# A change to a kernel

A Trainium2 kernel in Tile. Each change is traced through the code before it is run; then its result is given, and at the end why.

## The inputs

From the reference program:

~~~python
D_MODEL = 1024
BATCH = 1
SEQ = 1024
DEPTH = 1
DN_HEADS = 4
DN_HEAD_DIM = 128
DN_WIDTH = DN_HEADS * DN_HEAD_DIM
DN_CONV = 5
DN_CHUNK = 64
N_DIR = 2
SWA_Q_HEADS = 8
SWA_KV_HEADS = 2
SWA_HEAD_DIM = 64
SWA_WIDTH = SWA_Q_HEADS * SWA_HEAD_DIM
SWA_KV_WIDTH = SWA_KV_HEADS * SWA_HEAD_DIM
WINDOW = 128
BLOCK = 128
ROPE_THETA = 10000.0
EPS = 1e-6
MIX_WIDTH = DN_WIDTH + SWA_WIDTH
SPLITS = (DN_WIDTH, DN_WIDTH, DN_WIDTH, DN_WIDTH, N_DIR * DN_HEADS, N_DIR * DN_HEADS,
          SWA_WIDTH, SWA_KV_WIDTH, SWA_KV_WIDTH, SWA_WIDTH)
IN_WIDTH = 4 * DN_WIDTH + 2 * N_DIR * DN_HEADS + 2 * SWA_WIDTH + 2 * SWA_KV_WIDTH
GLA_HEADS = 4
GLA_DK = 64
GLA_DV = 128
GLA_GATE_RANK = 16
GLA_GATE_TAU = 16.0
GLA_CHUNK = 64
GLA_QK = GLA_HEADS * GLA_DK
GLA_V = GLA_HEADS * GLA_DV
ATTN_HEADS = 8
ATTN_HEAD_DIM = 64
ATTN_DIM = ATTN_HEADS * ATTN_HEAD_DIM
DILATED_PAIRS = ((128, 1), (512, 4), (2048, 16))
ATTN_BLOCK = 128
MIX_WIDTH_2 = GLA_V + ATTN_DIM
D_FF = 2816
N_MOD = 6
def setup_inputs(seed=0):
    out = dict(first_inputs(seed))
    for name, value in second_inputs(seed + 1).items():
        if name != "x":
            out[name + "_2"] = value
    return out
def setup_inputs(seed=0):
    import zlib
    import numpy as np
    out = dict(_drawn_inputs(seed))
    spreads = {}
    factors = {'norm_w': 4.099,
     'dn_out_norm_w': 6.542,
     'swa_q_norm_w': 8.0,
     'swa_k_norm_w': 8.0,
     'swa_sinks': 8.0,
     'norm1_g_2': 8.0,
     'gla_b_gate_2': 32.24,
     'gla_norm_g_2': 35.728,
     'q_norm_g_2': 33.474,
     'k_norm_g_2': 37.434,
     'norm2_g_2': 23.919,
     'conv_b_2': 26.539}
    for name, (base, spread) in spreads.items():
        noise = np.random.default_rng([zlib.crc32(name.encode()), seed]).standard_normal(out[name].shape)
        drawn = base * np.exp(spread * noise) if base else spread * noise
        out[name] = __import__('jax').numpy.asarray(drawn.astype(out[name].dtype))
    for name, factor in factors.items():
        out[name] = (out[name] * factor).astype(out[name].dtype)
    return out
~~~

## The kernel

This version passes the check below. Parts that the changes do not touch are left out, as marked.

~~~python
import re
import numpy as np
from contextlib import ExitStack
import concourse.bass as bass
import concourse.tile as tile
from concourse import mybir
from concourse._compat import with_exitstack
F32 = mybir.dt.float32
F32R = mybir.dt.float32r
BF16 = mybir.dt.bfloat16
I32 = mybir.dt.int32
U8 = mybir.dt.uint8
AF = mybir.ActivationFunctionType
ALU = mybir.AluOpType
AX = mybir.AxisListType
PSUM = bass.MemoryType.PSUM
DRAM = bass.MemoryType.DRAM
P = 128
S = 1024
H = 512
D = 1024
NK = 8
NB = 8
EPS = 1e-6
NEG = -1e30
DFF = 2816
NFF = DFF // P
BUFS_A = dict(wr=2, wh=6, wl=6, cv=4, acc=4, st=2, n1=4, n4=2, mb=1, tt=1, tmp=2)
BUFS_B = dict(qs=2, zs=2, ssb=6, pTs=3, yt=2, cmp=1, R=4, L=4, C=4, zt=2, ot=2, vn=2, S=4)
SWA_TAGS = ("qs", "zs", "ssb", "pTs", "yt")
SWA_RATE=0.6
ADA_A = 2
ADA_B = 2
NA = 48
BUFS_D = dict(vh=2, vl=1, tb=1, y=2, sp=2, qT=2, kT=2, ss=4, ph=2, pl=2, rd=1, yd=1)
BUFS_P = dict(wr=2, wh=8, wl=8, y=3, sq=1, st=2, gl=1)
BUFS_G = dict(e=4, sc=2, gv=2, gz=2, gj=1)
BUFS_F = dict(wr=2, wh=8, wl=8, u=1, xr=5)
ATT_P = 1.5
ATT_G = 1.0
G4 = [P, 4, P]
def bc(ap, n):
    return ap.unsqueeze(len(ap.shape)).to_broadcast(list(ap.shape) + [n])
def rep(ap, n):
    return ap.unsqueeze(1).to_broadcast([ap.shape[0], n] + list(ap.shape[1:]))
def run(g, n=None):
    while n is None or n > 0:
        if next(g, StopIteration) is StopIteration:
            return False
        n = n if n is None else n - 1
    return True
def merged(*gens):
    live = [iter(g) for g in gens]
    while live:
        for g in list(live):
            if not run(g, 1):
                live.remove(g)
            yield
def chained(*gens):
    for g in gens:
        yield from g
def merge(main, filler, ratio):
    due = 0.0
    for _ in main:
        due += ratio
        run(filler, int(due))
        due -= int(due)
@with_exitstack
def tile_two_blocks(ctx: ExitStack, tc: tile.TileContext, t, out, dbg=None, stop=None):
    nc = tc.nc
    dbg = dbg or {}
    V, A, G, T = nc.vector, nc.scalar, nc.gpsimd, nc.tensor
    dma = nc.sync.dma_start
    def pool(c, name, side=None, space=None):
        kw = dict(name=name, bufs=1)
        if side is not None:
            kw["side"] = side
        if space is not None:
            kw["space"] = space
        if space is not DRAM:
            kw["reuse_waits"] = "tile"
        return c.enter_context(tc.tile_pool(**kw))
# ... lines 83 to 86 left out
    def free(tag):
        if dbg or stop == "free":
            from concourse.tile import free_sbuf_bytes_per_partition as f
            print("FREE", tag, f(tc), [(p.name, p.current_size() // 128) for b, p in tc.pool_trace if b.op == "alloc" and not p._released])
    def dump(name, src):
        if name in dbg:
            dma(dbg[name], src)
    def dump_half(name, tiles):
        for h in range(2):
            if name in dbg:
                dma(dbg[name][:, h * H : (h + 1) * H], tiles[h])
    def load(pl, name, shape, src, dt=F32):
        tl = pl.tile(shape, dt, name=name, tag=name)
        dma(tl, src)
        return tl
    def scratch(name, shape):
        return dram.tile(shape, F32, name=name, tag=name)
    ident = load(cst, "ident", [P, P], t["ident"])
    ones = cst.tile([P, 1], F32, name="ones", tag="ones")
    V.memset(ones, 1.0)
    mods = cst.tile([P, 6, 8], F32, name="mods", tag="mods")
    silc = cst.tile([P, NK], F32, name="silc", tag="silc")
    def row(pl, name, n):
        return load(pl, name, [P, n], t[name].partition_broadcast(P))
    def rsqrt(dst, x, shape, tag, a=1.0, b=EPS):
        v = sm.tile(shape, F32, name=f"rv_{tag}", tag=f"rv_{tag}", bufs=2)
        ti = sm.tile(shape, I32, name=f"ri_{tag}", tag=f"ri_{tag}", bufs=2)
        u = sm.tile(shape, F32, name=f"ru_{tag}", tag=f"ru_{tag}", bufs=2)
        V.tensor_scalar(v, x, a, b, ALU.mult, ALU.add)
        V.tensor_scalar(ti, v.bitcast(I32), 1, None, ALU.logical_shift_right)
        V.tensor_scalar(dst.bitcast(I32), ti, -1.0, float(0x5F3759DF), ALU.mult, ALU.add)
        for _ in range(3):
            V.tensor_tensor(u, dst, dst, ALU.mult)
            V.scalar_tensor_tensor(u, u, -0.5, v, ALU.mult, ALU.mult)
            V.scalar_tensor_tensor(dst, u, 1.5, dst, ALU.add, ALU.mult)
        return v
    def hpage(name, dt=F32R, shape=None):
        return hp.tile(shape or [P, H], dt, name=name, tag="h", bufs=32)
    def split_to(src, name, hi=None, lo=None):
        hi = hpage(f"{name}h") if hi is None else hi
        lo = hpage(f"{name}l") if lo is None else lo
        A.activation(hi, src, AF.Copy)
        V.tensor_tensor(lo, src, hi.bitcast(F32), ALU.subtract)
        return hi, lo
    wctr = [0]
    def load_piece(page, src, shape):
        i = wctr[0]
        wctr[0] += 1
        raw, hi, lo = page("wr", f"wr{i}", shape), page("wh", f"wh{i}", shape, F32R), page("wl", f"wl{i}", shape, F32R)
        dma(raw, src)
        A.activation(hi, raw, AF.Copy)
        V.tensor_tensor(lo, raw, hi.bitcast(F32), ALU.subtract)
        return hi, lo
    def banks(c_, name, **bufs):
        pl = pool(c_, name, space=PSUM)
        return lambda tag, nm, shape=(P, H): pl.tile(list(shape), F32, name=nm, tag=tag, bufs=bufs[tag])
    def mm3(ps, ah, al, bh, bl, first, last):
        T.matmul(ps, ah, bh, start=first, stop=False)
        T.matmul(ps, ah, bl, start=False, stop=False)
        T.matmul(ps, al, bh, start=False, stop=last)
# ... lines 147 to 149 left out
            def steps(ws):
                for c in range(NB):
                    ps = pb("ps", f"{name}_{c}")
                    cols = slice((c % 4) * P, (c % 4 + 1) * P)
                    for k in range(NK):
                        hi, lo = src_[k][c // 4]
                        wh, wl = ws[k // 2]
                        mm3(ps[:, :n], hi[:, cols], lo[:, cols], wh[:, k % 2, :], wl[:, k % 2, :], k == 0, k == NK - 1)
                    evac(c, ps)
                    yield
# ... lines 160 to 162 left out
            def steps(ws):
                pss = []
                for h in range(2):
                    ps = pb("ps", f"{name}_{h}")
                    for k in range(NK):
                        wh, wl = ws[k // 4]
                        mm3(ps, wh[:, k % 4, :], wl[:, k % 4, :], src_[k][h][0], src_[k][h][1], k == 0, k == NK - 1)
                    pss.append(ps)
                    if h == 1:
                        evac(pss)
                    yield
            return loads, steps
        def project(jobs, ws):
            for i, (_, steps) in enumerate(jobs):
                nxt = [f() for f in jobs[i + 1][0]] if i + 1 < len(jobs) else None
                yield from steps(ws)
                ws = nxt
        return tm_job, fm_job, project
    def both(a, b):
        def steps(ws):
            n = len(a[0])
            s0, s1 = a[1](ws[:n]), b[1](ws[n:])
            for s_ in (s0, s1, s0, s1):
                for _ in range(4):
                    next(s_)
                    yield
            run(s0)
            run(s1)
        return a[0] + b[0], steps
    def fm_half(pp, w, hs, h, name, order=range(NK)):
        wh, wl = w
        ps = pp.tile([P, H], F32, name=name, tag="ps", bufs=8)
        for i, k in enumerate(order):
            mm3(ps, wh[:, k, :], wl[:, k, :], hs[k][h][0], hs[k][h][1], i == 0, i == NK - 1)
        return ps
    def norm_col(pb, accs, col, name):
        ps = pb(f"ssq_{name}", [P, 4])
        for c in range(4):
            for i, acc in enumerate(accs):
                T.matmul(ps[:, c : c + 1], acc[:, c * P : (c + 1) * P], ones, start=i == 0, stop=i == len(accs) - 1)
        rsqrt(col, ps, [P, 4], "n4", a=1.0 / D)
    def norm_row(pb, col, rows, name):
        ps = pb(f"rb_{name}")
        for c in range(4):
            cb = sm.tile([P, P], F32, name=f"cb_{name}{c}", tag="cb", bufs=2)
            V.tensor_copy(cb, col[:, c : c + 1].to_broadcast([P, P]))
            T.matmul(ps[:, c * P : (c + 1) * P], cb, ident, start=True, stop=True)
        A.activation(rows, ps, AF.Copy)
    def norm_half(pl, pp, acc, col, rows, name):
        pb = lambda nm, shape=(P, H): pp.tile(list(shape), F32, name=nm, tag="ps", bufs=8)
        norm_col(pb, acc, col, name)
        norm_row(pb, col, rows, name)
    def sq_sum(pl, accs, x, k, name):
        if k in (0, NK - 1):
            acc = pl.tile([P, H], F32, name=f"acc{name}{k}", tag="acc", bufs=4)
            accs.append(acc)
            A.activation(acc, x, AF.Square)
        else:
            sq = pl.tile([P, H], F32, name=f"sq_{name}{k}", tag="sq", bufs=2)
            A.activation(sq, x, AF.Square)
            G.tensor_tensor(accs[0], accs[0], sq, ALU.add)
    def out_proj(c_, wsrc, mix, resid, evac, gname, j, name, order, place):
        xp = pool(c_, f"x{name}", "right")
        wp = pool(c_, f"w{name}", "right")
        pp = pool(c_, f"pp{name}", space=PSUM)
        g = load(cst, gname, [P, NK], t[gname])
        gsc = cst.tile([P, NK], F32, name=f"gsc{name}", tag=f"gsc{name}")
        V.scalar_tensor_tensor(gsc, mods[:, j + 1, :], 1.0, g, ALU.add, ALU.mult)
        hs = [[None, None] for _ in range(NK)]
        tiles = {}
        for m in place:
            if m == "raw":
                raw0 = wp.tile([P, NK, P], F32, name=f"raw{name}0", tag="wr", bufs=2)
            else:
                tiles[m] = [wp.tile([P, NK, P], F32R, name=f"w{q}{name}{m}", tag=f"w{q}{m}") for q in "hl"]
        for h in range(2):
# ... lines 239 to 241 left out
            for m in range(NK):
                if h == 0:
                    wr = raw0 if m == 0 else wp.tile([P, NK, P], F32, name=f"raw{name}{m}", tag="wr", bufs=2)
# ... lines 245 to 248 left out
                xr = xp.tile([P, H], F32, name=f"xr{name}{h}{m}", tag="xr", bufs=12)
# ... lines 250 to 254 left out
            col = xp.tile([P, 4], F32, name=f"col{name}{h}", tag="col", bufs=2)
            rows = xp.tile([P, H], F32, name=f"rows{name}{h}", tag="rows", bufs=2)
# ... lines 257 to 265 left out
    def ada(page, pbank, js):
        for j in js:
            aac = page("aac", f"aac{j}")
            for k in range(NK):
                wa = page("wa", f"wa{j}_{k}") if k else aac
                dma(wa, t["w_ada_2"][j, k])
                A.activation(wa, wa, AF.Copy, scale=silc[:, k : k + 1])
                if k:
                    G.tensor_tensor(aac, aac, wa, ALU.add)
                yield
            ps = pbank(f"pada{j}", [P, 4])
            for i in range(4):
                T.matmul(ps[:, i : i + 1], aac[:, i * P : (i + 1) * P], ones, start=True, stop=True)
            md = mods[:, j // 2, 4 * (j % 2) : 4 * (j % 2) + 4]
            V.tensor_tensor(md, ps, md, ALU.add)
    zdram, szdram, kdram, vdram = (scratch(n, [S, 512]) for n in ("zdram", "szdram", "kdram", "vdram"))
    ydram = scratch("ydram", [512, S])
    qsdram = scratch("qsdram", [2, NB, P, 4 * P])
    mdram = scratch("mdram", [2, P * 2064])
    adram = scratch("adram", [NB, 2, P, 4 * P])
    cblk = scratch("cblk", [2, 2, P * 256])
    x1dram, x2dram = scratch("x1dram", [D, S]), scratch("x2dram", [D, S])
    mix = [[None, None] for _ in range(NK)]
    with ExitStack() as c1:
        pg = pool(c1, "pg1")
        pb = banks(c1, "ps1", ps=3, pt=3, pm=2)
        qk = [pg.tile([P, 2, S], F32, name=f"qk{h}", tag=f"qk{h}") for h in range(4)]
        def small(name, n, dt=F32):
            return pg.tile([P, NB, n], dt, name=name, tag=name)
# ... lines 295 to 299 left out
        rcol = pg.tile([P, NB], F32, name="rcol", tag="rcol")
        sv = pg.tile([P, NB, P], F32, name="sv", tag="sv")
        khh = [pg.tile([P, S], F32R, name=f"khh{g}", tag=f"khh{g}") for g in range(2)]
        klo = [pg.tile([64, S], F32R, name=f"klo{g}", tag=f"klo{g}") for g in range(2)]
        cw = pg.tile([P, 12, 5], F32, name="cw", tag="cw")
        smask = pg.tile([P, 3 * P], F32, name="smask", tag="smask")
        sinks = pg.tile([P, 8], F32, name="sinks", tag="sinks")
        tri = pg.tile([P, 4, P], F32, name="tri", tag="tri")
        trir = pg.tile([P, 2, P], F32R, name="trir", tag="trir")
        msk = pg.tile([P, 7, P], BF16, name="msk", tag="msk")
        onw = pg.tile([P, P], F32, name="onw", tag="onw")
        GT, LT, LE, GE = (tri[:, i, :] for i in range(4))
        GTr, LTr = trir[:, 0, :], trir[:, 1, :]
        groups = ([0, 7, 1, 6], [2, 5, 3, 4])
        def m_view(gi, ci):
            rows = mdram[gi].rearrange("(x r) -> x r", x=16)[4 * ci : 4 * ci + 4, : P * P]
            return rows.rearrange("h (p i) -> p h i", p=P)
        with ExitStack() as ca:
            ga = pool(ca, "ga", "right")
            rrow = ga.tile([P, S], F32, name="rrow", tag="rrow")
            def page(tag, name, shape=None, dt=F32):
                return ga.tile(shape or [P, H], dt, name=name, tag=tag, bufs=BUFS_A[tag])
# ... lines 322 to 325 left out
            def tables():
                for nm, scale in (("k", 1.0), ("q", 0.125)):
                    wr = page("st", f"nw{nm}", [P, P])
                    dma(wr, t[f"swa_{nm}_norm_w"].partition_broadcast(P))
                    for i in range(2):
                        tb = page("cv", f"tab{nm}{i}", [P, NB, 64])
                        dma(tb, t["rope"][:, i])
                        if scale == 1.0:
                            G.tensor_tensor(tb, tb, rep(wr[:, i * 64 : (i + 1) * 64], NB), ALU.mult)
                        else:
                            if i == 0:
                                A.activation(wr, wr, AF.Copy, scale=scale)
                            G.tensor_tensor(tb, tb, rep(wr[:, i * 64 : (i + 1) * 64], NB), ALU.mult)
                        tabs[nm, i] = tb
            def sums(y, n, Hn, ss, name):
                sq = page("acc", f"sq{name}", [P, n, Hn, 64])
                G.tensor_tensor(sq, y, y, ALU.mult)
                V.tensor_reduce(ss, sq, AX.X, ALU.add)
            def rotated(y, rr, n, Hn, c, nm, name):
                V.tensor_tensor(y, y, bc(rr, 64), ALU.mult)
                t1, t2 = page("acc", f"t1{name}", [P, n, Hn, 64]), page("acc", f"t2{name}", [P, n, Hn, 64])
                for i in range(n):
# ... lines 348 to 363 left out
            def kv_evac(c, ps):
                if c == 0:
                    norm_col(pbt, xacc[0], rcol[:, 0:4], "a0")
                    ys["ss"] = sm.tile([P, NB, 2], F32, name="ssk2", tag="ss2")
# ... lines 368 to 372 left out
                if c % 4 == 0:
                    ys[c // 4] = pg.tile([P, 4, 2, 64], F32, name=f"ky{c}", tag="wa", bufs=2)
# ... lines 375 to 378 left out
                if c == 7:
                    tables()
                    rr = sm.tile([P, NB, 2], F32, name="rrk2", tag="rr2")
# ... lines 382 to 391 left out
            def q_evac(g):
                def f(c, ps):
                    if c == 0:
                        ys["ss"] = sm.tile([P, NB, 4], F32, name=f"ssq{g}", tag="ss4", bufs=2)
# ... lines 396 to 401 left out
                    if c == 7:
                        rr = sm.tile([P, NB, 4], F32, name=f"rrq{g}", tag="rr4", bufs=2)
# ... lines 404 to 413 left out
            def evac_z(dst, g, nm):
                def f(c, ps):
                    zt = page("st", f"{nm}{g}_{c}", [P, 256])
                    A.activation(zt, ps[:, :256], AF.Silu, scale=rcol[:, c : c + 1])
                    dma(dst[c * P : (c + 1) * P, g * 256 : (g + 1) * 256], zt)
                return f
            def evac_dn(m):
                kind, hd = m // 4, m % 4
                def f(pss):
                    raw = [page("cv", f"raw{m}{h}", [P, H + 4]) for h in range(2)]
                    G.memset(raw[0][:, 0:2], 0.0)
# ... lines 425 to 553 left out
            def chunks(gi):
                for ci in range(4):
                    yield from m_chunk(gi, ci)
# ... lines 557 to 597 left out
            for i, f in enumerate(jobs[0][0]):
                for k in (2 * i, 2 * i + 1):
                    x_tile(0, k)
                ws0.append(f())
            for k in range(NK):
                x_tile(1, k)
# ... lines 604 to 607 left out
            ad = ada(
                lambda tag, nm: pg.tile([P, H], F32, name=nm, tag=tag, bufs=dict(aac=1, wa=2)[tag]), lambda nm, shape: pb("pm", nm, shape), range(4)
# ... lines 610 to 623 left out
        with ExitStack() as cb_:
            gb = pool(cb_, "gb", "right")
            gs = pool(cb_, "gs", "right")
            def page(tag, name, shape=None, dt=F32):
                return (gs if tag in SWA_TAGS else gb).tile(shape or G4, dt, name=name, tag=tag, bufs=BUFS_B[tag])
            def tiny(name, shape, bufs=3):
                return sm.tile(shape, F32, name=name, tag=re.sub(r"\d+", "", name), bufs=bufs)
            prog = [0]
            def swa():
                for b in range(NB):
                    for g in range(2):
                        kb0, kb1 = max(b - 1, 0), min(b + 2, NB)
                        n = (kb1 - kb0) * P
                        ks = slice(kb0 * P, kb1 * P)
                        mo = (kb0 - b + 1) * P
                        gs = slice(4 * g, 4 * g + 4)
                        nm_ = f"{b}{g}"
                        qst = page("qs", f"qs{nm_}", G4, F32R)
                        dma(qst.bitcast(F32), qsdram[g, b].rearrange("p (h d) -> p h d", h=4))
                        zt = page("zs", f"zs{nm_}", [P, 4, 64])
                        dma(zt, szdram[b * P : (b + 1) * P, g * 256 : (g + 1) * 256].rearrange("p (h d) -> p h d", h=4))
                        mx, den = tiny(f"wmx{nm_}", [P, 4]), tiny(f"wden{nm_}", [P, 4])
                        sts = []
                        for h in range(4):
                            pss = pb("pt", f"pss{nm_}{h}")
                            T.matmul(pss[:, :n], qst[:, h, :], khh[g][:, ks], start=True, stop=False)
                            T.matmul(pss[:, :n], qst[0:64, h, :], klo[g][:, ks], start=False, stop=True)
                            s_ = page("ssb", f"ssb{nm_}{h}", [P, 3 * P])
                            V.tensor_tensor_reduce(
                                out=s_[:, :n], in0=pss[:, :n], in1=smask[:, mo : mo + n], scale=1.0, scalar=NEG,
                                op0=ALU.add, op1=ALU.max, accum_out=mx[:, h : h + 1],
                            )
                            sts.append(s_)
                            yield
                        nm = tiny(f"wnm{nm_}", [P, 4])
                        V.tensor_tensor(mx, mx, sinks[:, gs], ALU.max)
                        V.tensor_scalar(nm, mx, -1.0, None, ALU.mult)
                        for h in range(4):
                            A.activation(sts[h][:, :n], sts[h][:, :n], AF.Exp, bias=nm[:, h : h + 1], accum_out=den[:, h : h + 1])
                        es = tiny(f"wes{nm_}", [P, 4])
                        V.tensor_tensor(es, sinks[:, gs], mx, ALU.subtract)
                        A.activation(es, es, AF.Exp)
                        V.tensor_tensor(den, den, es, ALU.add)
                        V.reciprocal(den, den)
                        G.tensor_tensor(zt, zt, bc(den, 64), ALU.mult)
                        yield
                        po = pb("pt", f"po{nm_}", [P, 4, 64])
                        pts = []
                        for i, kb in enumerate(range(kb0, kb1)):
                            pt = pb("pt", f"pT{nm_}{kb}", G4)
                            for h in range(4):
                                T.transpose(pt[:, h, :], sts[h][:, i * P : (i + 1) * P], ident)
                            pT = page("pTs", f"pTs{nm_}{kb}")
                            if kb % 2 == 0:
                                A.activation(pT, pt, AF.Copy)
                            else:
                                V.tensor_copy(pT, pt)
                            pts.append(pT)
                            yield
                        for h in range(4):
                            for i, kb in enumerate(range(kb0, kb1)):
                                T.matmul(po[:, h, :], pts[i][:, h, :], sv[:, kb, g * 64 : (g + 1) * 64], start=i == 0, stop=kb == kb1 - 1)
                        V.tensor_tensor(zt, zt, po, ALU.mult)
                        yield
                        pt = pb("pt", f"yp{nm_}", [P, 2, P])
                        for i in range(2):
                            T.transpose(pt[:, i, :], zt[:, 2 * i : 2 * i + 2, :].rearrange("p a b -> p (a b)"), ident)
                        yt = page("yt", f"yt{nm_}", [P, 2, P])
                        A.activation(yt, pt, AF.Copy)
                        dma(ydram[g * 256 : (g + 1) * 256, b * P : (b + 1) * P].rearrange("(i p) s -> p i s", p=P), yt)
                        prog[0] += 1
                        yield
            tw, odt = {}, {}
            def t_stage(gi):
                cs = groups[gi]
                cmp_ = page("cmp", f"cmp{gi}", [P, 2, 4, 64])
                for u in range(2):
                    dma(cmp_[:, u].rearrange("p a (h c) -> p (a h) c", c=16), cblk[gi, u].rearrange("(x p c) -> p x c", x=16, c=16))
                C, R, L, M = {}, {}, {}, {}
                for ci, c in enumerate(cs):
                    M[c] = hpage(f"M{c}", F32, G4)
                    dma(M[c], m_view(gi, ci))
                for ci, c in enumerate(cs):
                    def exp_(u, mk, dst, eng):
                        src = cmp_[:, u, ci, :].rearrange("p (h c) -> p h c", h=4).unsqueeze(2).to_broadcast([P, 4, 8, 16])
                        eng.tensor_tensor(
                            dst.rearrange("p h (n c) -> p h n c", c=16), src, rep(msk[:, mk, :].rearrange("p (n c) -> p n c", c=16), 4), ALU.mult
                        )
                        return dst
                    R[c] = exp_(0, 1, page("R", f"r4{c}"), V)
                    L[c] = exp_(1, 1, page("L", f"l4{c}"), V)
                    C[c] = exp_(0, 0, page("C", f"c4{c}"), G)
                yield
                for l in range(4, 7):
                    pr = {}
                    for c in cs:
                        b_ = page("zt", f"b{l}{c}")
                        G.tensor_tensor(b_, M[c], rep(msk[:, l - 2, :], 4), ALU.mult)
                        pp_ = pb("ps", f"pp{l}{c}", G4)
                        for h in range(4):
                            T.matmul(pp_[:, h, :], b_[:, h, :], R[c][:, h, :], start=True, stop=True)
                        pr[c] = page("ot", f"p{l}{c}")
                        A.activation(pr[c], pp_, AF.Copy)
                        yield
                    for c in cs:
                        px = pb("ps", f"px{l}{c}", G4)
                        for h in range(4):
                            T.matmul(px[:, h, :], L[c][:, h, :], pr[c][:, h, :], start=True, stop=True)
                        V.tensor_tensor(C[c], C[c], px, ALU.subtract)
                        yield
                    for c in cs:
                        pct = pb("ps", f"pc{l + 1}{c}", G4)
                        for h in range(4):
                            T.transpose(pct[:, h, :], C[c][:, h, :], ident)
                        if l < 6:
                            L[c] = page("L", f"l{l + 1}{c}")
                            V.tensor_tensor(L[c], pct, rep(msk[:, l + 1, :], 4), ALU.mult)
                            R[c] = page("R", f"r{l + 1}{c}")
                            G.tensor_tensor(R[c], C[c], rep(msk[:, l + 1, :], 4), ALU.mult)
                        else:
                            for d, mat in enumerate((LE, GE)):
                                tw[c, d] = hpage(f"tw{c}{d}", F32, G4)
                                V.tensor_tensor(tw[c, d], pct, rep(mat, 4), ALU.mult)
                        yield
            def scan(d, step, st):
                c = step if d == 0 else 7 - step
                cols = slice(c * P, (c + 1) * P)
                nm_ = f"{c}{d}"
                kt, vt, aT = page("R", f"kt{nm_}"), page("L", f"vt{nm_}"), page("C", f"aT{nm_}")
                dma(kt, kdram[cols, :].rearrange("p (h d) -> p h d", h=4))
                dma(vt, vdram[cols, :].rearrange("p (h d) -> p h d", h=4))
                dma(aT, adram[c, d].rearrange("p (h d) -> p h d", h=4))
                G.tensor_tensor(kt, kt, bc(edec[:, c, 4 * d : 4 * d + 4], P), ALU.mult)
                if st is not None:
                    pk = pb("ps", f"pk{nm_}", G4)
                    for h in range(4):
                        T.matmul(pk[:, h, :], qk[h][:, 0, cols], st[:, h, :], start=True, stop=True)
# ... lines 761 to 803 left out
                yield None
            def finish(cs):
                sso, ro = tiny(f"sso{cs[0]}", [P, 2, 4]), tiny(f"ro{cs[0]}", [P, 2, 4])
                zts = []
# ... lines 808 to 849 left out
            def swa_mix(f):
                for k in range(4):
                    yt = page("zt", f"ys{k}{f}", [P, H])
                    dma(yt, ydram[k * P : (k + 1) * P, f * H : (f + 1) * H])
                    mix[4 + k][f] = split_to(yt, f"my{k}{f}")
# ... lines 855 to 867 left out
        def evac1(xr, ps, m, cols):
            V.tensor_tensor(xr, ps, xr, ALU.add)
            dma(x1dram[m * P : (m + 1) * P, cols], xr)
# ... lines 871 to 879 left out
    with ExitStack() as c2:
        dp = pool(c2, "dp", "right")
        pg = pool(c2, "pg2", "right")
        pb = banks(c2, "ps2", ps=3, pa=2, pt=2, po=1)
        gq = [pg.tile([P, S], F32, name=f"gq{i}", tag=f"gq{i}") for i in range(2)]
        gk = [pg.tile([P, S], F32, name=f"gk{i}", tag=f"gk{i}") for i in range(2)]
        glrT = pg.tile([16, S], F32, name="glrT", tag="glrT")
# ... lines 887 to 891 left out
        def page(tag, name, shape, dt=F32):
            return dp.tile(shape, dt, name=name, tag=tag, bufs=BUFS_D[tag])
        kl = dp.tile([P, S], F32R, name="kl", tag="kl")
# ... lines 895 to 924 left out
        def attend(h, ready):
            qT, kT, tb, vv = ready
            hi_ = slice(64 * (h % 2), 64 * (h % 2) + 64)
            for j in range(NB // 2):
                ss = []
                den = dp.tile([P, 2], F32, name=f"ade{h}{j}", tag="ade", bufs=2)
                for b in (2 * j, 2 * j + 1):
# ... lines 932 to 935 left out
                    mx = dp.tile([P, 2], F32, name=f"amx{h}{b}", tag="amx", bufs=4)
# ... lines 937 to 954 left out
                for g0 in range(0, 2 * j + 2, 2):
# ... lines 956 to 962 left out
                    V.tensor_tensor(pl[:, :n], pt[:, :n], ph[:, :n].bitcast(F32), ALU.subtract)
                    def pv(g, x, start=False, stop=False):
                        a = 2 * P * (g - g0)
                        n1 = P if g == 2 * j + 1 else 2 * P
                        T.matmul(po[:, 2 * P - n1 : 2 * P], vv[:, g], x[:, a : a + n1], start=start, stop=stop)
# ... lines 968 to 979 left out
        def heads(h0, h1):
            ready = {h0: prep(h0)}
            for h in range(h0, h1):
                if h + 1 < h1:
                    ready[h + 1] = prep(h + 1)
                yield from attend(h, ready.pop(h))
                yield
        def load_mixa(i):
            for f in range(2):
                hi, lo = hpage(f"ma{i}{f}h"), hpage(f"ma{i}{f}l")
                dma(lo.bitcast(F32), yadram[i * P : (i + 1) * P, f * H : (f + 1) * H])
                A.activation(hi, lo.bitcast(F32), AF.Copy)
                V.tensor_tensor(lo, lo.bitcast(F32), hi.bitcast(F32), ALU.subtract)
                mixa[i][f] = (hi, lo)
        with ExitStack() as ca:
            ga = pool(ca, "ga2")
            def page2(tag, name, shape=None, dt=F32):
                return ga.tile(shape or [P, H], dt, name=name, tag=tag, bufs=BUFS_P[tag])
            tm_job, fm_job, project = projections(page2, pb, hs)
            ys = {}
            def a_evac(dst, g, nm):
                def f(c, ps):
                    if c % 4 == 0:
                        ys[nm, g, "ss"] = sm.tile([P, 4, 4], F32, name=f"ass{nm}{g}{c}", tag="ss4", bufs=2)
# ... lines 1004 to 1011 left out
                    if c % 4 == 3:
                        rr = sm.tile([P, 4, 4], F32, name=f"arr{nm}{g}{c}", tag="rr4", bufs=2)
# ... lines 1014 to 1024 left out
            def store(dst, g, nm, func=AF.Copy):
                def f(c, ps):
                    zt = page2("st", f"{nm}{g}_{c}", [P, 256])
                    if func is AF.Copy and c % 2:
                        V.tensor_copy(zt, ps[:, :256])
                    else:
                        A.activation(zt, ps[:, :256], func)
                    dma(dst[c * P : (c + 1) * P, g * 256 : (g + 1) * 256], zt)
                return f
            def gv_glr(c, ps):
                store(gvdram, 0, "gv")(c, ps)
                gl = page2("gl", f"gl{c}", [P, 16])
                V.tensor_copy(gl, ps[:, 256:272])
                pt = pb("pt", f"glp{c}", [16, P])
                T.transpose(pt, gl, ident)
                V.tensor_copy(glrT[:, c * P : (c + 1) * P], pt)
            def fm_evac(m):
                def f(pss):
                    for h in range(2):
                        A.activation((gq + gk)[m][:, h * H : (h + 1) * H], pss[h], AF.Copy, scale=0.125 if m < 2 else 1.0)
                return f
# ... lines 1046 to 1062 left out
        with ExitStack() as cg:
            gp = pool(cg, "gp")
            def page3(tag, name, shape=None, dt=F32):
                return gp.tile(shape or [P, H], dt, name=name, tag=tag, bufs=BUFS_G[tag])
            gmask = gp.tile([P, 7, P], U8, name="gmask", tag="gmask")
# ... lines 1068 to 1075 left out
            sel = gp.tile([P, 2], F32, name="sel", tag="sel")
# ... lines 1077 to 1079 left out
            qb = [[gp.tile([P, 4, 2, 64], F32, name=f"qb{i}{m}", tag=f"qb{i}{m}") for m in range(2)] for i in range(2)]
            for q_ in qb[0] + qb[1]:
                G.memset(q_, 0.0)
            def own(h):
                ps = pb("ps", f"pd{h}", [P, 4, 2, 2])
                for m in range(2):
                    pr = page3("e", f"qk{m}{h}")
                    G.tensor_tensor(pr, gq[m][:, h * H : (h + 1) * H], gk[m][:, h * H : (h + 1) * H], ALU.mult)
                    for c in range(4):
                        T.matmul(ps[:, c, m, :], pr[:, c * P : (c + 1) * P], sel, start=True, stop=True)
                dg = pg.tile([P, 16], F32, name=f"dg{h}", tag="dg", bufs=2)
                A.activation(dg, ps.rearrange("p c m e -> p (c m e)"), AF.Copy)
                V.tensor_tensor(sc[h].rearrange("p c m e i -> p (c m e) i"), rep(ident, 16), bc(dg, P), ALU.mult)
            def scores(h, q_, k_, lev):
                b = 1 << lev
                odd = lambda x: x.rearrange("p (n t b) -> p n t b", t=2, b=b)[:, :, 1, :]
                for c2 in range(2):
                    ps = pb("ps", f"ps{lev}{h}{c2}", [P, 2, 2, 2, 64])
                    for c in range(2):
                        cc = 2 * c2 + c
                        for m in range(2):
                            T.matmul(ps[:, c, m], k_[m][:, cc * P : (cc + 1) * P], q_[m][:, cc], start=True, stop=True)
                    d_ = sc[h][:, 2 * c2 : 2 * c2 + 2].rearrange("p c m e (n t b) -> p (c m e) n t b", t=2, b=b)[:, :, :, 1, :]
                    V.copy_predicated(d_, rep(odd(gmask[:, lev, :]), 8), ps.rearrange("p c m e (n b) -> p (c m e) n b", b=b))
            def gla():
# ... lines 1105 to 1152 left out
                egl2 = pg.tile([P, 2, NB], F32, name="egl2", tag="egl2")
# ... lines 1154 to 1170 left out
                Sbd = [gp.tile([P, 2, 2, P], F32, name=f"Sbd{i}", tag=f"Sbd{i}") for i in range(2)]
                for i in range(2):
                    G.memset(Sbd[i], 0.0)
                for c in range(NB):
# ... lines 1175 to 1204 left out
                    sso, ro = (pg.tile([P, 4], F32, name=f"{n_}{c}", tag=n_, bufs=2) for n_ in ("gss", "gro"))
# ... lines 1206 to 1234 left out
        def evac2(xr, ps, m, cols):
            V.scalar_tensor_tensor(xr, ps, mods[:, 2, m : m + 1], xr, ALU.mult, ALU.add)
            dma(x2dram[m * P : (m + 1) * P, cols], xr)
# ... lines 1238 to 1241 left out
    with ExitStack() as cf:
        fw = pool(cf, "fw")
        ap_ = pool(cf, "act", "right")
        act = [ap_.tile([P, S], F32, name=f"act{j}", tag=f"act{j}") for j in range(NFF)]
        fcw = load(ap_, "fcw", [P, 2 * NFF, 3], t["conv_w_2"])
        fcb = load(ap_, "fcb", [P, 2 * NFF], t["conv_b_2"])
        def page4(tag, name, shape, dt=F32):
            return fw.tile(shape, dt, name=name, tag=tag, bufs=BUFS_F[tag])
        with ExitStack() as cu:
            pp = pool(cu, "ppu", space=PSUM)
            nxt = {}
            def up_w(m):
                nxt[m] = [load_piece(page4, t["w_up_2"][m][:, 4 * i : 4 * i + 4, :], [P, 4, P]) for i in range(2)]
            ad = ada(lambda tag, nm: page4("xr", nm, [P, H]), lambda nm, shape: pp.tile(shape, F32, name=nm, tag="ps", bufs=4), range(10, 12))
# ... lines 1256 to 1258 left out
            for i, m in enumerate(ms):
                j = i // 2
                ws = nxt.pop(m)
                ps = pp.tile([P, S], F32, name=f"up{m}", tag="ps", bufs=4)
# ... lines 1263 to 1279 left out
        with ExitStack() as cw_:
            pp = pool(cw_, "ppw", space=PSUM)
            for g in range(2):
                ps = [[pp.tile([P, H], F32, name=f"dn{g}{m}{h}", tag=f"dn{m}{h}", bufs=1) for h in range(2)] for m in range(4)]
# ... lines 1284 to 1305 left out
    same = lambda l: (r >> l) == (c >> l)
# ... lines 1307 to 1317 left out
    smask = np.where(np.abs(kk - r) <= P, 0.0, NEG).astype(f)
# ... lines 1319 to 1370 left out
def kernel(**inputs):
# ... lines 1372 to 1375 left out
    for name, a in _layout(inputs).items():
        arrays[f"in_{name}"] = a
        aps[name] = nc.dram_tensor(f"in_{name}", a.shape, mybir.dt.from_np(a.dtype), kind="ExternalInput").ap()
    out = nc.dram_tensor("out_t", (D, S), F32, kind="ExternalOutput").ap()
# ... lines 1380 to 1384 left out
~~~

## The check

Each version is built for the chip and then run in the instruction-level simulator with its race detector on. The run must end, and the outputs must be finite and agree with the reference within bounds. A version can fail by a data race, a semaphore race, a deadlock, NaN or inf, wrong values, a read of memory that it has not written, or a refusal by the build. The simulator fills memory that was never written with NaN and refuses most reads of bytes that still belong to an earlier tile. Tile gives a tile its slot at its first write; tiles of one tag take their slots in the order in which the code first writes them, while other ready work may be reordered; a deadlock over slots is found when the kernel is built.

## Change 1, to the kernel above

~~~diff
--- before.py
+++ after.py
@@ -26,9 +26,10 @@
 DFF = 2816
 NFF = DFF // P
 BUFS_A = dict(wr=2, wh=6, wl=6, cv=4, acc=4, st=2, n1=4, n4=2, mb=1, tt=1, tmp=2)
-BUFS_B = dict(qs=2, zs=2, ssb=6, pTs=3, yt=2, cmp=1, R=4, L=4, C=4, zt=2, ot=2, vn=2, S=4)
-SWA_TAGS = ("qs", "zs", "ssb", "pTs", "yt")
-SWA_RATE=0.6
+BUFS_B = dict(qs=2, zs=2, ssb=8, pTs=3, cmp=1, R=4, L=4, C=4, zt=2, ot=2, vn=2, S=4)
+SWA_TAGS = ("qs", "zs", "ssb", "pTs")
+SWA_RATE=0.9
+PS_B = dict(ps=2, pm=1, pq=2, pt=2, po=1)
 ADA_A = 2
 ADA_B = 2
 NA = 48
@@ -288,7 +289,6 @@
     mix = [[None, None] for _ in range(NK)]
     with ExitStack() as c1:
         pg = pool(c1, "pg1")
-        pb = banks(c1, "ps1", ps=3, pt=3, pm=2)
         qk = [pg.tile([P, 2, S], F32, name=f"qk{h}", tag=f"qk{h}") for h in range(4)]
         def small(name, n, dt=F32):
             return pg.tile([P, NB, n], dt, name=name, tag=name)
@@ -316,6 +316,7 @@
             return rows.rearrange("h (p i) -> p h i", p=P)
         with ExitStack() as ca:
             ga = pool(ca, "ga", "right")
+            pb = banks(ca, "ps1", ps=3, pt=3, pm=2)
             rrow = ga.tile([P, S], F32, name="rrow", tag="rrow")
             def page(tag, name, shape=None, dt=F32):
                 return ga.tile(shape or [P, H], dt, name=name, tag=tag, bufs=BUFS_A[tag])
@@ -624,75 +625,85 @@
         with ExitStack() as cb_:
             gb = pool(cb_, "gb", "right")
             gs = pool(cb_, "gs", "right")
+            pb = banks(cb_, "psb", **PS_B)
             def page(tag, name, shape=None, dt=F32):
                 return (gs if tag in SWA_TAGS else gb).tile(shape or G4, dt, name=name, tag=tag, bufs=BUFS_B[tag])
             def tiny(name, shape, bufs=3):
                 return sm.tile(shape, F32, name=name, tag=re.sub(r"\d+", "", name), bufs=bufs)
-            prog = [0]
+            def swa_scores(b, g):
+                kb0, kb1 = max(b - 1, 0), min(b + 2, NB)
+                n = (kb1 - kb0) * P
+                ks = slice(kb0 * P, kb1 * P)
+                mo = (kb0 - b + 1) * P
+                gs = slice(4 * g, 4 * g + 4)
+                nm_ = f"{b}{g}"
+                qst = page("qs", f"qs{nm_}", G4, F32R)
+                dma(qst.bitcast(F32), qsdram[g, b].rearrange("p (h d) -> p h d", h=4))
+                zt = page("zs", f"zs{nm_}", [P, 4, 64])
+                dma(zt, szdram[b * P : (b + 1) * P, g * 256 : (g + 1) * 256].rearrange("p (h d) -> p h d", h=4))
+                mx, den = tiny(f"wmx{nm_}", [P, 4]), tiny(f"wden{nm_}", [P, 4])
+                sts = []
+                for h in range(4):
+                    pss = pb("pq", f"pss{nm_}{h}")
+                    T.matmul(pss[:, :n], qst[:, h, :], khh[g][:, ks], start=True, stop=False)
+                    T.matmul(pss[:, :n], qst[0:64, h, :], klo[g][:, ks], start=False, stop=True)
+                    s_ = page("ssb", f"ssb{nm_}{h}", [P, 3 * P])
+                    V.tensor_tensor_reduce(
+                        out=s_[:, :n], in0=pss[:, :n], in1=smask[:, mo : mo + n], scale=1.0, scalar=NEG,
+                        op0=ALU.add, op1=ALU.max, accum_out=mx[:, h : h + 1],
+                    )
+                    sts.append(s_)
+                    yield
+                nm = tiny(f"wnm{nm_}", [P, 4])
+                V.tensor_tensor(mx, mx, sinks[:, gs], ALU.max)
+                V.tensor_scalar(nm, mx, -1.0, None, ALU.mult)
+                for h in range(4):
+                    A.activation(sts[h][:, :n], sts[h][:, :n], AF.Exp, bias=nm[:, h : h + 1], accum_out=den[:, h : h + 1])
+                es = tiny(f"wes{nm_}", [P, 4])
+                V.tensor_tensor(es, sinks[:, gs], mx, ALU.subtract)
+                A.activation(es, es, AF.Exp)
+                V.tensor_tensor(den, den, es, ALU.add)
+                V.reciprocal(den, den)
+                G.tensor_tensor(zt, zt, bc(den, 64), ALU.mult)
+                yield sts, zt
+            def swa_values(b, g, sts, zt):
+                kb0, kb1 = max(b - 1, 0), min(b + 2, NB)
+                nm_ = f"{b}{g}"
+                pts = []
+                for i, kb in enumerate(range(kb0, kb1)):
+                    pt = pb("pt", f"pT{nm_}{kb}", G4)
+                    for h in range(4):
+                        T.transpose(pt[:, h, :], sts[h][:, i * P : (i + 1) * P], ident)
+                    pT = page("pTs", f"pTs{nm_}{kb}")
+                    if kb % 2 == 0:
+                        A.activation(pT, pt, AF.Copy)
+                    else:
+                        V.tensor_copy(pT, pt)
+                    pts.append(pT)
+                    yield
+                po = pb("po", f"po{nm_}", [P, 4, 64])
+                for h in range(4):
+                    for i, kb in enumerate(range(kb0, kb1)):
+                        T.matmul(po[:, h, :], pts[i][:, h, :], sv[:, kb, g * 64 : (g + 1) * 64], start=i == 0, stop=kb == kb1 - 1)
+                V.tensor_tensor(zt, zt, po, ALU.mult)
+                yield
+                pt = pb("pt", f"yp{nm_}", [P, 2, P])
+                for i in range(2):
+                    T.transpose(pt[:, i, :], zt[:, 2 * i : 2 * i + 2, :].rearrange("p a b -> p (a b)"), ident)
+                yt = pg.tile([P, 2, P], F32, name=f"yt{nm_}", tag="wa", bufs=2)
+                A.activation(yt, pt, AF.Copy)
+                dma(ydram[g * 256 : (g + 1) * 256, b * P : (b + 1) * P].rearrange("(i p) s -> p i s", p=P), yt)
+                yield
             def swa():
+                last = None
                 for b in range(NB):
                     for g in range(2):
-                        kb0, kb1 = max(b - 1, 0), min(b + 2, NB)
-                        n = (kb1 - kb0) * P
-                        ks = slice(kb0 * P, kb1 * P)
-                        mo = (kb0 - b + 1) * P
-                        gs = slice(4 * g, 4 * g + 4)
-                        nm_ = f"{b}{g}"
-                        qst = page("qs", f"qs{nm_}", G4, F32R)
-                        dma(qst.bitcast(F32), qsdram[g, b].rearrange("p (h d) -> p h d", h=4))
-                        zt = page("zs", f"zs{nm_}", [P, 4, 64])
-                        dma(zt, szdram[b * P : (b + 1) * P, g * 256 : (g + 1) * 256].rearrange("p (h d) -> p h d", h=4))
-                        mx, den = tiny(f"wmx{nm_}", [P, 4]), tiny(f"wden{nm_}", [P, 4])
-                        sts = []
-                        for h in range(4):
-                            pss = pb("pt", f"pss{nm_}{h}")
-                            T.matmul(pss[:, :n], qst[:, h, :], khh[g][:, ks], start=True, stop=False)
-                            T.matmul(pss[:, :n], qst[0:64, h, :], klo[g][:, ks], start=False, stop=True)
-                            s_ = page("ssb", f"ssb{nm_}{h}", [P, 3 * P])
-                            V.tensor_tensor_reduce(
-                                out=s_[:, :n], in0=pss[:, :n], in1=smask[:, mo : mo + n], scale=1.0, scalar=NEG,
-                                op0=ALU.add, op1=ALU.max, accum_out=mx[:, h : h + 1],
-                            )
-                            sts.append(s_)
+                        for r in swa_scores(b, g):
                             yield
-                        nm = tiny(f"wnm{nm_}", [P, 4])
-                        V.tensor_tensor(mx, mx, sinks[:, gs], ALU.max)
-                        V.tensor_scalar(nm, mx, -1.0, None, ALU.mult)
-                        for h in range(4):
-                            A.activation(sts[h][:, :n], sts[h][:, :n], AF.Exp, bias=nm[:, h : h + 1], accum_out=den[:, h : h + 1])
-                        es = tiny(f"wes{nm_}", [P, 4])
-                        V.tensor_tensor(es, sinks[:, gs], mx, ALU.subtract)
-                        A.activation(es, es, AF.Exp)
-                        V.tensor_tensor(den, den, es, ALU.add)
-                        V.reciprocal(den, den)
-                        G.tensor_tensor(zt, zt, bc(den, 64), ALU.mult)
-                        yield
-                        po = pb("pt", f"po{nm_}", [P, 4, 64])
-                        pts = []
-                        for i, kb in enumerate(range(kb0, kb1)):
-                            pt = pb("pt", f"pT{nm_}{kb}", G4)
-                            for h in range(4):
-                                T.transpose(pt[:, h, :], sts[h][:, i * P : (i + 1) * P], ident)
-                            pT = page("pTs", f"pTs{nm_}{kb}")
-                            if kb % 2 == 0:
-                                A.activation(pT, pt, AF.Copy)
-                            else:
-                                V.tensor_copy(pT, pt)
-                            pts.append(pT)
-                            yield
-                        for h in range(4):
-                            for i, kb in enumerate(range(kb0, kb1)):
-                                T.matmul(po[:, h, :], pts[i][:, h, :], sv[:, kb, g * 64 : (g + 1) * 64], start=i == 0, stop=kb == kb1 - 1)
-                        V.tensor_tensor(zt, zt, po, ALU.mult)
-                        yield
-                        pt = pb("pt", f"yp{nm_}", [P, 2, P])
-                        for i in range(2):
-                            T.transpose(pt[:, i, :], zt[:, 2 * i : 2 * i + 2, :].rearrange("p a b -> p (a b)"), ident)
-                        yt = page("yt", f"yt{nm_}", [P, 2, P])
-                        A.activation(yt, pt, AF.Copy)
-                        dma(ydram[g * 256 : (g + 1) * 256, b * P : (b + 1) * P].rearrange("(i p) s -> p i s", p=P), yt)
-                        prog[0] += 1
-                        yield
+                        if last:
+                            yield from swa_values(*last)
+                        last = (b, g, *r)
+                yield from swa_values(*last)
             tw, odt = {}, {}
             def t_stage(gi):
                 cs = groups[gi]
~~~

### Trace

1. The diff, hunk by hunk.
   - Constants: `ssb` goes from 6 to 8, the `yt` entry leaves `BUFS_B` and `SWA_TAGS`, `SWA_RATE` goes from 0.6 to 0.9, and `PS_B = dict(ps=2, pm=1, pq=2, pt=2, po=1)` is new.
   - `c1`: the line `pb = banks(c1, "ps1", ps=3, pt=3, pm=2)` goes.
   - `ca`: the same pool is opened on `ca`, after `ga`.
   - `cb_`: `pb = banks(cb_, "psb", **PS_B)` is new, and `prog` goes.
   - `swa` is split into `swa_scores` and `swa_values`, with the values one (b, g) pair behind. Scores use PSUM tag `pq`, transposes `pt`, and the output product `po`. `yt` now comes from pool `pg` under tag `wa`, bufs 2.

2. PSUM space. A bank holds 2 KiB per partition and there are 8, as the Trainium skill's PSUM page states. `ps1` takes 3+3+2 = 8 and `psb` takes 2+1+2+2+1 = 8. Are the two ever open together? `ps1` is entered on `ca`, and `with ExitStack() as cb_` stands at the same indent after `ca`, so `ps1` is closed first. The largest tiles are [P, 512] F32 or [P, 4, 128] F32, 2048 bytes, one bank each. `po` is [P, 4, 64], 1024 bytes. The space closes.

3. Could a bank of `psb` be written while an old `ps1` tile is still read? `pool` sets `kw["reuse_waits"] = "tile"` for every space except DRAM, so both PSUM pools carry it. A new tile over old bytes then waits for the earlier tile's accesses, by that setting.

4. The name `pb`. It is a local of the whole function, and closures such as the lambda in `ada(... pb("pm", nm, shape), range(4)` look it up when called. Is it called before binding? In the printed lines between `c1` opening and `ca` opening nothing calls `pb`; the left-out lines 295 to 299 cannot be checked. If `ad` is still advanced inside `cb_`, it meets the new `pb`, and `pm` exists there with one slot. Its tile is written by four matmuls and read by the add to `md` at once, so one slot serves it. After `cb_`, `out_proj` opens its own `pp`, and `c2` binds its own `pb`.

5. The driver by hand. First trip (0,0): `swa_scores` yields None four times, then `yield sts, zt`. Its loop ends with r = (sts, zt). `last` is None, so no values run, and `last` becomes (0, 0, sts, zt). Second trip (0,1): scores of (0,1), then `swa_values(0, 0, sts, zt)`, then `last` is replaced. A middle trip (4,0) runs scores (4,0), then values (3,1). The last trip (7,1) runs values (7,0), and the line after the loops runs values (7,1). All 16 pairs are written once to `ydram`. The pair's r is a two-tuple, so `*r` fills the two last parameters.

6. Slots of `ssb`. Scores (0,0) takes four and scores (0,1) takes four: 8 live, exactly `ssb=8`. Scores (1,0) needs four more. Does it wait on something behind it? The last reads of the (0,0) tiles are the transposes in values (0,0), which the code writes before scores (1,0). The wait is on earlier instructions, so it is met. With 6 slots this order would have stuck; the raised count closes it.

7. Slots of `zs`, 2. `zt` of (0,0) and (0,1) are both live after scores (0,1). The DMA into the third, in (1,0), waits for the `yp` transposes of (0,0), which come earlier. `qs`, 2: each `qst` is finished within its own four heads. Its `page` call still sees the pool: `gs = slice(...)` is local to `swa_scores`, while `page` closes over the outer `gs`.

8. Tiny tiles with 3 slots. `wmx` and `wden` end inside scores, at the subtract into `es` and the multiply into `zt`. None is carried into values. `den` is consumed by `G.tensor_tensor(zt, zt, bc(den, 64), ...)` before the yield, so holding it back a pair does no harm.

9. PSUM tags in SWA. `pq`, 2: pss is written by two matmuls and read by one `tensor_tensor_reduce`; the reduce needs an `ssb` slot, free by step 6. `pt`, 2: each pT is copied out to `pTs` before the third transpose set. `pTs`, 3: a middle block has three kb, all live until the `po` matmuls; the next pair's first pTs waits for those, which are earlier. `po`, 1: first written after the pts loop and read once by V. The old version held `po` named but unwritten over the same loop; now it is created later. No cycle results. The `po` accumulation runs each head's group to its stop before the next head's start. By the Trainium skill's PSUM page, a start clears written bits of the bank, not data, so the finished heads keep their sums.

10. `yt` under `wa`. Other `wa` tiles are `ky` [P, 4, 2, 64] F32, 2048 bytes, and ada's [P, H] F32, 2048 bytes. `yt` is 1024 bytes, so the slot size stays. `pg` belongs to `c1` and is open in `cb_`. Could the shared slots tangle? A `yt` ends with its DMA to `ydram`. A `wa` tile of ada ends with its add into `aac`. Neither depends on the other tag user's later tile. The `ky` tiles belong to `kv_evac`, whose projections run in `ca`; its remaining lines are left out.

11. Scheduling with `ps` from 3 to 2. In `t_stage`, pp is copied to `pr`, px is subtracted into `C`, and pct is read by one or two V operations. Each allocates one bank and reads it in the same stretch, so two slots cycle. At l = 6, pct feeds both tw tiles, whose pages come from `h`. `scan` prints only pk; its other PSUM tiles, and those of `finish`, are left out. Whether any holds more than two `ps`, two `pt` or one `pm` at once cannot be seen. This is the main unseen exposure to deadlock.

12. `prog`. Its printed uses are the list and `prog[0] += 1`, both removed. The driver lines 855 to 867 are left out, so a reader of it there cannot be excluded.

13. SBUF space. `ssb` grows by 2 × 1536 = 3072 bytes and `yt` returns 2 × 1024 = 2048, net +1024 bytes per partition. The growth is small and the total cannot be formed from the printed lines.

14. Order through DRAM. `swa_mix` reads `ydram` rows for half f. Tile orders a read after writes traced before it. Does the lag leave the last pair untraced? The trailing `yield from swa_values(*last)` belongs to the generator, so draining it writes pair (7,1). The driver that drains it is left out. At rate 0.9 the generator advances further per main step than at 0.6, which offsets the lag of one pair.

15. Weighing. No printed line gives a fault. The riskiest new access is a scores tile taking an `ssb` slot while the previous pair is still pending; `ssb=8` together with values written before the next scores closes it. What remains is the smaller `ps` and `pm` counts in left-out `scan` and `finish`, then a hidden use of `prog`. The forecast is that the version passes.

Verdict before the run: it passes the check (chance of passing: 82 in 100).

### Result

The version deadlocked.

~~~text
DeadlockException: Deadlock detected!
Tile p41_4631 (needed by I-4632, InstActivation from kernel.py::737) is waiting for a slot of tag 'ot' of pool 'gb' (bufs=2); all of that tag's slots are held by p40_4597, p47_4617.
Tile px40_4652 (needed by I-4653, InstMatmult from kernel.py::742) is waiting for a slot of tag 'ps' of pool 'psb' (bufs=2); all of that tag's slots are held by pp41_4626, pp46_4640.
Tile b51_4806 (needed by I-4807, InstTensorTensor from kernel.py::732) is waiting for a slot of tag 'zt' of pool 'gb' (bufs=2); all of that tag's slots are held by b50_4771, b57_4787.
Tile c42_5150 (needed by I-5151, InstTensorTensor from kernel.py::720) is waiting for a slot of tag 'C' of pool 'gb' (bufs=4); all of that tag's slots are held by c40_4570, c41_4582, c46_4588, c47_4576.
If the tiles on a line above must be live at the same time, raise bufs= for their tag or give some of them another tag.
  line 1391, in kernel: with tile.TileContext(nc, schedule_with_timeline_sim=True) as tc:
~~~

## Trying a fix

In `t_stage(0)`, with chunks 0, 7, 1, 6, every `pr` is written before any `px` reads one. The message shows `p40` and `p47` holding both `ot` slots, so `p41` waits. Its input `pp41` and the following `pp46` hold both `ps` slots. `px40`, the next `ps` tile, therefore cannot start; only its matmuls end the use of `p40`. The cycle is closed. The `zt` line (`b50`, `b57`) and the `C` line (`c42`) wait behind it. With `ps=3`, `px40` had a third bank; `PS_B` cut this to 2, which step 11 wrongly let pass. A third `ps` bank must come back within eight. Moving `po` into `pq` frees one without SBUF, keeps two `pq` slots and also covers levels 5 and 6 and `t_stage(1)`.

~~~diff
--- before.py
+++ after.py
@@ -30,5 +30,5 @@
 SWA_TAGS = ("qs", "zs", "ssb", "pTs")
 SWA_RATE=0.9
-PS_B = dict(ps=2, pm=1, pq=2, pt=2, po=1)
+PS_B = dict(ps=3, pm=1, pq=2, pt=2)
 ADA_A = 2
 ADA_B = 2
@@ -682,5 +682,5 @@
                     pts.append(pT)
                     yield
-                po = pb("po", f"po{nm_}", [P, 4, 64])
+                po = pb("pq", f"po{nm_}", [P, 4, 64])
                 for h in range(4):
                     for i, kb in enumerate(range(kb0, kb1)):
~~~

`px40` now takes the third `ps` bank, frees `p40`, and the chain moves again. The total is 3+1+2+2 = 8 banks. A `po` in `pq` waits only for score reductions written earlier, and later scores wait for its one reader, so sharing adds no cycle. The remaining risk is a hidden fault in the left-out parts of `scan` or `finish`, where `pm` fell from 2 to 1. A pass is more likely. Chance of passing: 79 in 100.

The patched version passed the check.

The run confirms that the build orders this version and the simulator accepts it; the patched version was not run on a chip. The patch cures the cycle but gives up the separate `po` bank, so `po` now shares `pq` with the scores. No run tested that move alone. "A third `ps` bank must come back" is too strong: four `ot` slots would also let `pp41` and `pp46` drain. `ot=2` for four `pr` tiles still leans on `ps=3`.

## Why change 1 failed

The deciding rule, from the message and the code, is that a tile holds its slot until its last reader. A PSUM tile whose last reader copies it into a new tile is therefore released only when that copy can be written, and the copy needs a slot of its own. Before the change the third `ps` bank protected these loops: it let the first product of the second loop run while two undrained tiles waited.

On a chip. The build stops while the instructions are being ordered, so no program exists and nothing reaches a chip.

The trace in hindsight. Step 11 went wrong: "pp is copied to `pr`, px is subtracted into `C` ... so two slots cycle." It assumed that the copy could always run, and did not count the slots of its destination. The printed `ot=2`, the loop `for c in cs` over four chunks, and the separate second loop reading `pr[c]` were enough to find the fault by hand.

The step then placed the exposure in `scan` and `finish`, although the fault stands in printed lines. Step 15's "No printed line gives a fault" is therefore false.

The removal of `prog` in step 12 and the smaller `pt` and `pm` counts did not stop the patched version, which keeps all three edits. It puts `ps` back to 3, so it says nothing of `scan` and `finish` with two `ps` banks.

The bank sum of 8, the eight live `ssb` tiles and the net 1024 bytes recount correctly. Step 6's "With 6 slots this order would have stuck" does not follow, however. The third `ssb` tile of (0,1) would wait for the transposes of (0,0). The code writes those later, but they need only `pt` and `pTs` slots and no tile of (0,1), so they can be scheduled first. A wait on later code deadlocks only when that code in turn needs something that the waiter holds up, as px40 does here.

To carry over. When a change lowers the bufs of a tag or of the tag it is copied to, or keeps more of their tiles live, take every loop that evacuates the source tag and count the slots of the destination too. If more evacuated tiles stay live than the destination has slots, the blocked source tiles keep their slots. If the instruction that frees the destination writes a tile of the source tag, as `px` does here, a slot of that tag must remain for it.
